# A change to a kernel

A Trainium2 kernel in raw Bass. Each change is traced through the code before it is run; then its result is given, and at the end why.

## The inputs

From the reference program:

~~~python
D_MODEL = 1024
BATCH = 1
SEQ = 256
DEPTH = 1
MEM_LEN = 256
N_BRANCH = 3
MIX_W = D_MODEL // 2
CONV_K = 3
SB_HEADS = 8
SB_HEAD_DIM = MIX_W // SB_HEADS
SB_BLOCK = 128
RET_HEADS = 4
RET_HEAD_DIM = MIX_W // RET_HEADS
RET_CHUNK = 128
XA_HEADS = 4
XA_HEAD_DIM = D_MODEL // XA_HEADS
D_FF = 4 * D_MODEL
ROPE_BASE = 10000.0
EPS = 1e-6
SPLIT_POINTS = tuple(MIX_W * i for i in range(1, 11))
IN_COLS = 10 * MIX_W + N_BRANCH * D_MODEL
DEPTH_2 = 2
N_A_LAYERS = DEPTH_2 // 2
N_B_LAYERS = DEPTH_2 - N_A_LAYERS
DN_ALPHA = (2 * DEPTH_2) ** 0.25
DN_BETA = (8 * DEPTH_2) ** -0.25
SSD_EXPAND = 2
SSD_D_INNER = SSD_EXPAND * D_MODEL
SSD_HEAD_DIM = 64
SSD_N_HEADS = SSD_D_INNER // SSD_HEAD_DIM
SSD_N_GROUPS = 8
SSD_HEADS_PER_GROUP = SSD_N_HEADS // SSD_N_GROUPS
SSD_D_STATE = 128
SSD_CONV = 4
SSD_CHUNK = 128
SSD_GN = SSD_N_GROUPS * SSD_D_STATE
SSD_CONV_DIM = SSD_D_INNER + 2 * SSD_GN
SSD_IN_DIM = 2 * SSD_D_INNER + 2 * SSD_GN + SSD_N_HEADS
SSD_DT_MIN = 0.001
def setup_inputs(seed=0):
    out = dict(first_inputs(seed))
    for name, value in second_inputs(seed + 1).items():
        if name != "x":
            out[name + "_2"] = value
    return out
def setup_inputs(seed=0):
    import zlib
    import numpy as np
    out = dict(_drawn_inputs(seed))
    spreads = {}
    factors = {'b_gate': 8.0,
     'conv_b': 5.17,
     'ret_norm_g': 8.0,
     'norm_xa_g': 8.0,
     'norm_mem_g': 8.0,
     'norm_mlp_g': 3.18,
     'ssd_conv_b_2': 5.761,
     'ssd_D_2': 3.034,
     'ssd_norm_g_2': 7.69,
     'kv_norm_g_2': 8.0,
     'q_norm_g_2': 8.0,
     'ffn_conv_b_2': 6.644}
    for name, (base, spread) in spreads.items():
        noise = np.random.default_rng([zlib.crc32(name.encode()), seed]).standard_normal(out[name].shape)
        drawn = base * np.exp(spread * noise) if base else spread * noise
        out[name] = __import__('jax').numpy.asarray(drawn.astype(out[name].dtype))
    for name, factor in factors.items():
        out[name] = (out[name] * factor).astype(out[name].dtype)
    return out
~~~

## The kernel

This version passes the check below. Parts that the changes do not touch are left out, as marked.

~~~python
import math
from contextlib import ExitStack
import concourse.bass as bass
import numpy as np
from concourse import mybir
F32 = mybir.dt.float32
F32R = mybir.dt.float32r
I32 = mybir.dt.int32
ALU = mybir.AluOpType
ACT = mybir.ActivationFunctionType
AX_X = mybir.AxisListType.X
P = 128
T = 256
NT = T // P
D = 1024
KD = D // P
MIX = D // 2
SB_HEADS, SB_DIM = 8, 64
RET_HEADS, RET_DIM = 4, 128
XA_HEADS, XA_DIM = 4, 256
D_FF = 4 * D
INNER = 2 * D
SSD_HEADS, SSD_P, SSD_GROUPS = 32, 64, 8
XBC = INNER + 2 * SSD_GROUPS * P
MLA_HEADS, NOPE, ROPE = 8, 128, 64
# ... lines 26 to 30 left out
TRI = 3 * P
SLOTS = 5
# ... lines 33 to 36 left out
SSD_UNITS, SSD_PER_UNIT = 16, 4
SSD_RING = 6
LEAD, LEAD_K = 2 * 256 + SSD_HEADS, (3, 3, 2)
BC_ORDER = (6, 7, 0, 1, 2, 3, 4, 5)
def ssd_steps():
    steps = [("none", 0)] * SSD_PER_UNIT
# ... lines 43 to 59 left out
    last = groups - 1
# ... lines 61 to 63 left out
C_IDENT, C_TRI, C_BIG, C_MASK, C_INVF, C_END = 0, 128, 256, 384, 768, 800
# ... lines 65 to 91 left out
class Plan:
    def __init__(self):
        self.units, self.at = [], {}
        self.drains, self.fills = [0] * 8, [0] * 8
        self.use = {}
# ... lines 97 to 99 left out
        self.at[key] = len(self.units)
        self.units.append((w.rearrange("(k p) n -> p k n", p=P)[:, k0:k0 + kt, c0:c0 + n], kt, n))
    def gemm(self, key, unit, bank=None):
# ... lines 103 to 105 left out
        self.use[key] = (bank, self.drains[bank], ("unit", self.at[unit]))
# ... lines 107 to 109 left out
        self.use[key] = (bank, self.drains[bank], ("fill", self.fills[bank]))
# ... lines 111 to 113 left out
        bank, self.turn = self.turn, (self.turn + 1) % 4
# ... lines 115 to 117 left out
        self.use[key] = (bank, self.drains[bank], (signal, value))
        self.drains[bank] += 1
    def sums(self, name, last, banks):
# ... lines 121 to 148 left out
def plan(w):
# ... lines 150 to 153 left out
    SQ, SK, SV, RET, CB, CC, CH, GATE = (MIX * j for j in (3, 4, 5, 6, 0, 1, 2, 10))
# ... lines 155 to 379 left out
def build(nc, w, out):
    plan_ = plan(w)
    use, at, units = plan_.use, plan_.at, plan_.units
    ctx = ExitStack()
    with ctx:
        def sb(name, shape, dt=F32):
            return ctx.enter_context(nc.sbuf_tensor(name, shape, dt))
        def sem(name):
            return ctx.enter_context(nc.semaphore(name))
# ... lines 389 to 392 left out
        h_both = sb("h_both", [P, 2, KD, T], F32R)
        h_hi, h_lo = h_both[:, 0], h_both[:, 1]
        r_hi, r_lo = sb("r_hi", [P, KD, T], F32R), sb("r_lo", [P, KD, T], F32R)
        cst = sb("cst", [P, C_END])
        pv = sb("pv", [P, 5 * P])
        row_dt, row_alog, row_d = sb("row_dt", [P, SSD_HEADS]), sb("row_alog", [P, SSD_HEADS]), sb("row_d", [P, SSD_HEADS])
        row_kv, row_q = sb("row_kv", [P, KV_RANK]), sb("row_q", [P, Q_RANK])
        rows = sb("rows", [P, 2, D])
        xn = sb("xn", [P, NT, D])
        bn = sb("bn", [P, 8, 2, 6])
        mv = sb("mv", [P, 8, 2])
        msq, ms, rstd, mhalf = (sb(n, [P, 8]) for n in ("msq", "ms", "rstd", "mhalf"))
        inv_ms = sb("inv_ms", [P, NT])
        nmx, rsum, rinv = (sb(n, [P, 2, 2]) for n in ("nmx", "rsum", "rinv"))
        ang, turns = sb("ang", [P, NT, 32]), sb("turns", [P, NT, 32])
        pos_i, pos_f = sb("pos_i", [P, NT], I32), sb("pos_f", [P, NT])
        cosm, sinm = sb("cosm", [P, NT, 32]), sb("sinm", [P, NT, 32])
# ... lines 410 to 418 stand in the diff
            n = int(np.prod(shape))
            assert off + n <= ARENA, (off, n)
            v = arena[:, off:off + n]
            if len(shape) == 2:
                v = v.rearrange("p (a b) -> p a b", a=shape[0])
            return v
        ident, tri, mask3, invf = cst[:, C_IDENT:C_TRI], cst[:, C_TRI:C_BIG], cst[:, C_MASK:C_INVF], cst[:, C_INVF:C_END]
        big2 = cst[:, C_BIG:C_MASK].unsqueeze(1).to_broadcast([P, 2, P])
# ... lines 427 to 449 left out
        xs = room(8320, NT, D)
# ... lines 451 to 457 left out
        fcv = [[room(5200 + 512 * (2 * b + x), 2, T) for x in range(2)] for b in range(2)]
        bcT, xsN, szN = room(0, 16, T), room(4096, NT, INNER), room(8192, NT, INNER)
        spad = [room(12288 + 520 * b, 2, T + 4) for b in range(2)]
# ... lines 461 to 467 stand in the diff
        qrT, krT, krN = room(9600, 4, T), room(6144, 2, T), room(10880, NT, P)
        mss = [room(11136 + TRI * b, TRI) for b in range(2)]
        mp = [room(11904 + TRI * b, TRI) for b in range(2)]
        mpT = [room(12672 + TRI * b, TRI) for b in range(2)]
        rtmp = room(13440, 4, 256)
        ftN = room(8192, NT, LEAD)
        psum = ctx.enter_context(nc.psum_tensor("psum", [P, 8, 512], F32))
        bank = [psum[:, i, :] for i in range(8)]
        landed = [sem(f"landed{i}") for i in range(SLOTS)]
        hi_split, lo_split = sem("hi_split"), sem("lo_split")
        hi_begun = sem("hi_begun")
        unit_used = sem("unit_used")
        bank_summed = sem("bank_summed")
        filled = [sem(f"filled{i}") for i in range(8)]
        drained = [sem(f"drained{i}") for i in range(8)]
        x_in = [sem(f"x_in{t}") for t in range(NT)]
        ident_in = sem("ident_in")
        cst_in, cst_a_in, pv_in = sem("cst_in"), sem("cst_a_in"), sem("pv_in")
        mem_in, small_in, pos_in = sem("mem_in"), sem("small_in"), sem("pos_in")
        row_in = [sem(f"row_in{s}") for s in range(2)]
        act_step, dve_step = sem("act_step"), sem("dve_step")
        pool_step = sem("pool_step")
        x_hi = sem("x_hi")
        conv_lo, merged_lo, up_lo, f_lo, f_tap = (sem(n) for n in ("conv_lo", "merged_lo", "up_lo", "f_lo", "f_tap"))
        g_mix_in, squared = sem("g_mix_in"), sem("squared")
        x_scaled = [sem(f"x_scaled{t}") for t in range(NT)]
        first_in, first_hi, zeroed = sem("first_in"), sem("first_hi"), sem("zeroed")
        ms_ready, rstd_ready = sem("ms_ready"), sem("rstd_ready")
        normed = sem("normed")
        row_landed = [sem(f"row_landed{i}") for i in range(SSD_RING)]
        rows_stored, row_masked, s_exp = sem("rows_stored"), sem("row_masked"), sem("s_exp")
        sb_ln, sb_l_ready, sb_exp, sb_a_ready, sb_av = (sem(n) for n in ("sb_ln", "sb_l_ready", "sb_exp", "sb_a_ready", "sb_av"))
        q_rot, rg_sig, ret_out, merged_done = (sem(n) for n in ("q_rot", "rg_sig", "ret_out", "merged_done"))
# ... lines 501 to 507 stand in the diff
        sin_arg, sin_done, stored = (sem(n) for n in ("sin_arg", "sin_done", "stored"))
        block = ctx.enter_context(nc.Block())
        def view(buf, kt, n):
            return buf[:, 0:kt * n].rearrange("p (k n) -> p k n", k=kt)
        def wait_bank(eng, key):
            b, _, (kind, n) = use[key]
            if kind == "unit":
                eng.wait_ge(unit_used, n + 1)
            elif kind == "fill":
                eng.wait_ge(filled[b], n + 1)
            else:
                eng.wait_ge({"sb_av": sb_av, "ssd_y": ssd_y, "m_o": m_o, "bank_summed": bank_summed}[kind], n)
            return bank[b]
        def wait_drained(eng, key):
            b, n, _ = use[key]
            eng.wait_ge(drained[b], n + 1)
        def wait_w(eng, h):
            if h % 4 == 3:
                wait_drained(eng, ("CB", h // 4))
# ... lines 527 to 532 left out
        for u, (src, kt, n) in enumerate(units):
            pieces = 1 if len(src.shape) == 3 else kt
            landings.append(16 * pieces + (landings[u - SLOTS] if u >= SLOTS else 0))
        group_power = []
        @block.sync
        def _(sp):
            x_tiles = w["x"][0].rearrange("(t p) n -> p t n", p=P)
            sp.dma_start(xn[:, 0, :], x_tiles[:, 0, :]).then_inc(x_in[0], 16)
            def decay_row(h):
# ... lines 542 to 553 stand in the diff
            for u, (src, kt, n) in enumerate(units):
                for h in rows_at.get(u, ()):
                    decay_row(h)
                if u == 1:
# ... lines 558 to 563 left out
                if u >= SLOTS:
                    sp.wait_ge(unit_used, u - SLOTS + 1)
                dst = view(raw[u % SLOTS], kt, n)
                if len(src.shape) == 3:
                    sp.dma_start(dst, src).then_inc(landed[u % SLOTS], 16)
                    continue
                for k in range(kt):
                    sp.dma_start(dst[:, k, :].rearrange("p (h c) -> p h c", h=src.shape[2]), src[:, k]).then_inc(landed[u % SLOTS], 16)
# ... lines 572 to 578 left out
        def _(pool):
            def row(slot, vector):
                pool.dma_start(rows[:, slot, :], vector.partition_broadcast(P)).then_inc(row_in[slot], 16)
# ... lines 582 to 629 left out
            after_norm(1)
            row(1, w["final_g"])
            rsqrt_tiles()
            after_norm(2)
# ... lines 634 to 645 stand in the diff
                    group_power.append(powers[0])
            rsqrt(4)
            group_power.append(powers[0])
            pool.wait_ge(ssd_y, SSD_HEADS)
# ... lines 650 to 666 left out
        def _(act):
            A = nc.scalar.activation
            steps, parts, nxt = [0], [0], [0]
            def mark(ins):
                ins.then_inc(act_step, 1)
                steps[0] += 1
            def chain(ins):
                mark(ins)
                act.wait_ge(act_step, steps[0])
            def split(u):
                _, kt, n = units[u]
                act.wait_ge(landed[u % SLOTS], landings[u])
                A(whi[u % SLOTS][:, 0:kt * n], raw[u % SLOTS][:, 0:kt * n], ACT.Copy).then_inc(hi_split, 1)
# ... lines 680 to 683 left out
            def hi_half(i):
# ... lines 685 to 687 left out
                A(whi[s][:, c], raw[s][:, c], ACT.Copy).then_inc(hi_split if i else hi_begun, 1)
                nxt[0] += i
            def part(dst, src):
                A(dst, src, ACT.Copy).then_inc(x_hi, 1)
# ... lines 692 to 694 left out
            def copy_bank(dst, key, src):
                b = wait_bank(act, key)
                A(dst, src(b), ACT.Copy).then_inc(drained[use[key][0]], 1)
# ... lines 698 to 700 left out
            def scaled_part_bank(dst, key, col):
                b = wait_bank(act, key)
                for ct in range(2):
                    A(dst[:, ct, :], b[:, T * ct:T * ct + T], ACT.Copy, scale=pv[:, col + ct:col + ct + 1]).then_inc(x_hi, 1)
                    parts[0] += 1
            act.dma_start(xn[:, 1, :], w["x"][0].rearrange("(t p) n -> p t n", p=P)[:, 1, :]).then_inc(x_in[1], 16)
            act.dma_start(ident, w["constants"][:, C_IDENT:C_TRI]).then_inc(ident_in, 16)
# ... lines 708 to 711 left out
            A(whi[0][:, 0:UNIT // 2], raw[0][:, 0:UNIT // 2], ACT.Copy).then_inc(first_hi, 1)
            act.wait_ge(rstd_ready, NT)
            for c in range(2):
                A(xs[:, 1, 512 * c:512 * c + 512], xn[:, 1, 512 * c:512 * c + 512], ACT.Copy, scale=rstd[:, 1:2]).then_inc(x_scaled[1], 1)
            act.wait_ge(landed[0], 16)
            A(whi[0][:, UNIT // 2:], raw[0][:, UNIT // 2:], ACT.Copy).then_inc(hi_split, 1)
# ... lines 718 to 723 left out
            for name in ("sq", "sk"):
                for j in range(2):
# ... lines 726 to 728 left out
                    else:
                        b = wait_bank(act, (name, j))
                        A(skT[0][0:64, 2 * j:2 * j + 2, :], pair(b)[0:64], ACT.Copy)
                        A(skT[1][64:P, 2 * j:2 * j + 2, :], pair(b)[64:P], ACT.Copy).then_inc(drained[use[(name, j)][0]], 1)
# ... lines 733 to 743 left out
            for k in range(14):
                if k:
                    hi()
                if k < SB_HEADS:
# ... lines 748 to 751 left out
                    A(t_, t_, ACT.Ln, bias=1.0).then_inc(sb_ln, 1)
                if k == 0:
                    hi()
                if 1 <= k <= SB_HEADS:
                    wait_drained(act, ("bet", k - 1))
                    a = sb_a[(k - 1) % 2]
                    A(a, a, ACT.Exp).then_inc(sb_exp, 1)
# ... lines 759 to 773 left out
            for n in range(3):
                for hf in range(2):
                    for g in range(3):
# ... lines 777 to 781 left out
                        if g < 2:
# ... lines 783 to 788 left out
                            A(sig[g][:, 1, :], b[:, T:2 * T], ACT.Sigmoid, bias=pv[:, col + 1:col + 2])\
                                .then_inc(drained[use[("gate", n, hf, g)][0]], 1)
# ... lines 791 to 817 left out
            for k in range(XA_HEADS + 3):
# ... lines 819 to 823 left out
                if 1 <= k <= XA_HEADS:
                    i = k - 1
                    b = wait_bank(act, ("xs", i))
                    act.wait_ge(xa_max, i + 1)
                    for t in range(NT):
                        e = A(xp[i % 2][:, t, :], b[:, T * t:T * t + T], ACT.Exp, bias=nmx[:, i % 2, t:t + 1],
                              scale=XA_DIM ** -0.5, accum_out=rsum[:, i % 2, t:t + 1])
                    e.then_inc(drained[use[("xs", i)][0]], 1)
# ... lines 832 to 840 left out
            def low_copy(dst, keys):
# ... lines 842 to 844 left out
                A(dst, psum[:, b0:b0 + 2, T:2 * T], ACT.Copy).then_inc(low_out, 1)
            def mlp_group(g):
                if g == MLP_GROUPS - 1:
                    b = wait_bank(act, ("up", g))
                    A(up_r[g % 3], pair(b), ACT.Relu).then_inc(drained[use[("up", g)][0]], 1)
# ... lines 850 to 854 left out
                A(r_hi[:, 2 * (g % 3):2 * (g % 3) + 2, :], up_s[g % 3], ACT.Copy).then_inc(x_hi, 1)
# ... lines 856 to 880 left out
            act.wait_ge(dt_sum, 1)
            chain(A(dtv[:, :, :], dtb[:, :, :], ACT.Abs))
            chain(A(dtv[:, :, :], dtv[:, :, :], ACT.Exp, scale=-1.0))
            A(dtv[:, :, :], dtv[:, :, :], ACT.Ln, bias=1.0).then_inc(dt_log, 1)
            act.wait_ge(small_in, 96)
            A(expa[:, :], row_alog[:, :], ACT.Exp).then_inc(dt_log, 1)
# ... lines 887 to 892 left out
            def xs_copy(j):
                copy_bank(xsN[:, :, 256 * j:256 * j + 256], ("xsN", j), pair)
            for m in range(16):
# ... lines 896 to 904 left out
                for ct in range(2):
                    A(scv[m % 2][:, ct, :], b[:, T * ct:T * ct + T], ACT.Identity, scale=pv[:, 96 + tile + ct:97 + tile + ct],
                      bias=pv[:, 520 + tile + ct:521 + tile + ct])
                A(spad[m % 2][:, :, 3:3 + T], pair(b), ACT.Copy).then_inc(drained[use[key][0]], 1)
                if m >= 10:
                    xs_copy(m - 10)
# ... lines 911 to 916 stand in the diff
                    for g in range(2):
                        y = yN[q % 2][:, t, 256 * g:256 * g + 256]
                        A(y, y, ACT.Copy, scale=rstd[:, 2 * t + g:2 * t + g + 1]).then_inc(y_done, 1)
# ... lines 920 to 927 stand in the diff
                        if u in (2, 4, 6, 8):
                            for t in range(NT):
                                key, c = ("zz", u // 2 - 1, t), MIX * (u // 2 - 1)
                                b = wait_bank(act, key)
                                A(szN[:, t, c:c + MIX], b[:, :], ACT.Tanh, scale=0.5).then_inc(z_tanh, 1)
                        if u < SSD_UNITS - 1:
                            hi_half(0)
                    if (u, n) == (0, 3):
                        decay(0)
# ... lines 937 to 942 stand in the diff
                            group_norm(h // 8 - 1)
                    if what == "scale":
                        for i in range(2):
# ... lines 946 to 954 left out
            def ffn_first(layer, g, x):
# ... lines 956 to 971 left out
                if direct:
                    A(fpad[p_][x][:, :, 2:2 + T], pair(b), ACT.Copy).then_inc(drained[use[("fu", layer, g, x)][0]], 1)
# ... lines 974 to 978 left out
            def ffn_part(layer, g):
                act.wait_ge(f_prod, 11 * layer + g + 1)
                A(r_hi[:, 2 * (g % 4):2 * (g % 4) + 2, :], fcv[g % 2][0], ACT.Copy).then_inc(x_hi, 1)
# ... lines 982 to 1052 left out
            A(krT[64:P, 1, :], b[64:P, 0:T], ACT.Copy).then_inc(drained[use[("latk", 1)][0]], 1)
# ... lines 1054 to 1082 left out
        def _(dve):
            V = nc.vector
            steps, parts, nxt, powers = [0], [0], [0], [0]
            lows = [0]
            def mark(ins):
                ins.then_inc(dve_step, 1)
                steps[0] += 1
            def chain(ins):
                mark(ins)
                dve.wait_ge(dve_step, steps[0])
# ... lines 1093 to 1102 left out
            def lo_piece(i):
# ... lines 1104 to 1106 left out
                ins = V.tensor_tensor(wlo[s][:, c], raw[s][:, c], whi[s][:, c].bitcast(F32), ALU.subtract)
# ... lines 1108 to 1110 left out
            def lo_half(i):
                if nxt[0] < n_units:
# ... lines 1113 to 1115 left out
                    else:
                        dve.wait_ge(hi_begun, nxt[0] - at[("zz", 0, 0)] - 1)
                    s, c = nxt[0] % SLOTS, slice(kt * n // 2 * i, kt * n // 2 * (i + 1))
                    ins = V.tensor_tensor(wlo[s][:, c], raw[s][:, c], whi[s][:, c].bitcast(F32), ALU.subtract)
# ... lines 1120 to 1126 left out
            def part_bank(lo_, hi_, key, tiles):
                b = wait_bank(dve, key)
                part(lo_[:, tiles, :], pair(b), hi_[:, tiles, :]).then_inc(drained[use[key][0]], 1)
# ... lines 1130 to 1135 left out
            def scaled_part_bank(lo_, hi_, key, tile, col):
# ... lines 1137 to 1139 left out
                for ct in range(2):
                    ins = V.scalar_tensor_tensor(lo_[:, tile + ct, :], b[:, T * ct:T * ct + T], pv[:, col + ct:col + ct + 1],
# ... lines 1142 to 1146 left out
            def done(key):
                return drained[use[key][0]]
# ... lines 1149 to 1206 left out
            def layer_norm(name, uses, alpha=ALPHA, lo_name=None, rms=False, piece=None):
# ... lines 1208 to 1215 left out
                def finish(t, after=None):
# ... lines 1217 to 1220 left out
                    def weigh(c):
                        key = name(c, t)
                        x_, b = xn[:, t, halves[c]], bank[use[key][0]][:, :]
                        if rms:
                            ins = V.tensor_tensor(x_, b, rows[:, 1, halves[c]], ALU.mult)
                        else:
                            ins = V.scalar_tensor_tensor(x_, b, mv[:, t, 0:1], rows[:, 0, halves[c]], ALU.subtract, ALU.mult)
                        ins.then_inc(done(key), 1)
                    def scale(c):
# ... lines 1230 to 1281 left out
            for i, half_rounded in enumerate((first_hi, hi_split)):
                dve.wait_ge(half_rounded, 1)
                c = slice(UNIT // 2 * i, UNIT // 2 * (i + 1))
                ins = V.tensor_tensor(wlo[0][:, c], raw[0][:, c], whi[0][:, c].bitcast(F32), ALU.subtract)
# ... lines 1286 to 1316 left out
            for k in range(14):
# ... lines 1318 to 1358 left out
                if k in (10, 11):
                    x_ = rN[k - 10]
                    for t in range(NT):
# ... lines 1362 to 1373 left out
                        dve.wait_ge(dve_step, steps[0])
                        V.tensor_tensor(x_[:, t, :], ropet[:, 0, :], ropet[:, 1, :], ALU.add).then_inc(q_rot, 1)
                if k in (12, 13):
                    j = k - 12
                    b = wait_bank(dve, ("cb", j))
                    V.tensor_tensor(ccT[j], ccT[j], pair(b), ALU.mult).then_inc(done(("cb", j)), 1)
                    part(r_lo[:, 2 * j:2 * j + 2, :], ccT[j], r_hi[:, 2 * j:2 * j + 2, :]).then_inc(conv_lo, 1)
            step = 0
            for n in range(3):
                for hf in range(2):
                    for g in range(3):
                        lo()
                        head = step - 2
                        if 0 <= head < RET_HEADS:
                            b = wait_bank(dve, ("rs", head))
                            V.tensor_tensor(rsT[head % 2], b[:, 0:TRI], ca[:, A_D3 + TRI * head:A_D3 + TRI * (head + 1)], ALU.mult)\
                                .then_inc(done(("rs", head)), 1)
                        if step == 6:
# ... lines 1392 to 1395 left out
                            dve.wait_ge(dve_step, steps[0])
# ... lines 1397 to 1399 left out
                        if step == 7:
                            wait_inverse(ret_inverse)
                            for t in range(NT):
# ... lines 1403 to 1406 left out
                                ins.then_inc(done(("ro", t)), 1)
# ... lines 1408 to 1414 left out
                        if step == 9:
                            dve.wait_ge(dve_step, steps[0])
# ... lines 1417 to 1421 left out
                        if g == 2:
                            for j in range(2):
# ... lines 1424 to 1430 left out
                                V.tensor_tensor(m if n == 0 else scaled[j], pair(b), sig[j], ALU.mult).then_inc(done(key), 1)
# ... lines 1432 to 1460 left out
            for k in range(XA_HEADS + 3):
# ... lines 1462 to 1464 left out
                if 1 <= k <= XA_HEADS:
                    i = k - 1
                    b = wait_bank(dve, ("xs", i))
# ... lines 1468 to 1471 left out
                    wait_drained(dve, ("xs", i))
# ... lines 1473 to 1480 left out
            def xa_sum(c, tiles):
                for t in tiles:
                    key, x_ = ("wxo", c, t), xn[:, t, halves[c]]
                    b = wait_bank(dve, key)
                    V.tensor_tensor(x_, x_, b[:, :], ALU.add).then_inc(done(key), 1)
# ... lines 1486 to 1500 left out
            def mean_squares():
                xa_stats(1)
                dve.wait_ge(dve_step, steps[0])
                for t in range(NT):
                    mark(V.bn_aggr(mv[:, t, :], bn[:, t, 0:2, :]))
                dve.wait_ge(dve_step, steps[0])
# ... lines 1507 to 1534 left out
            for b in range(2):
                mark(V.memset(spad[b][:, :, 0:3], 0.0))
            dve.wait_ge(dve_step, steps[0])
            for t in range(NT):
                wait_drained(dve, ("ft4", 1, t))
            V.tensor_tensor(dtb[:, :, :], ftN[:, :, 512:LEAD], row_dt[:, :].unsqueeze(1).to_broadcast([P, NT, SSD_HEADS]), ALU.add)\
                .then_inc(dt_sum, 1)
            lo()
            for m in range(16):
                if 2 <= m < 15:
                    lo()
                key = ("bc", BC_ORDER[m]) if m < 8 else ("xc", m - 8)
                tile = 16 + 2 * BC_ORDER[m] if m < 8 else 2 * (m - 8)
# ... lines 1548 to 1563 stand in the diff
                        y = scv[m % 2][:, ct, :]
                        ins = V.scalar_tensor_tensor(y, spad[m % 2][:, ct, tap:tap + T], pv[:, 32 * tap + tile + ct:32 * tap + tile + ct + 1],
                                                     y, ALU.mult, ALU.add)
                        if tap:
                            mark(ins)
                    if tap:
# ... lines 1570 to 1575 stand in the diff
                        V.scalar_tensor_tensor(dta[:, t, :], dtv[:, t, :], -1.0, expa[:, :], ALU.mult, ALU.mult).then_inc(dta_ready, 1)
            def prepare(q):
                hs, cols = slice(8 * q, 8 * q + 8), slice(MIX * q, MIX * q + MIX)
                for j in range(2):
                    wait_drained(dve, ("xsN", 2 * q + j))
                    if q >= 2:
                        wait_drained(dve, ("yT", 2 * (q - 2) + j))
                for t in range(NT):
                    x3 = xsN[:, t, cols].rearrange("p (h d) -> p h d", d=SSD_P)
                    y3 = yN[q % 2][:, t, :].rearrange("p (h d) -> p h d", d=SSD_P)
                    mark(V.tensor_tensor(y3, x3, row_d[:, hs].unsqueeze(2).to_broadcast([P, 8, SSD_P]), ALU.mult))
                dve.wait_ge(dve_step, steps[0])
# ... lines 1588 to 1593 stand in the diff
                V.tensor_tensor(y, y, pair(b), ALU.add).then_inc(done(("y", g)), 1)
            def gate(q):
                for g in range(2):
                    wait_drained(dve, ("y", 2 * q + g))
                for t in range(NT):
                    y = yN[q % 2][:, t, :]
                    wait_drained(dve, ("zz", q, t))
                    mark(V.tensor_tensor(y, y, szN[:, t, MIX * q:MIX * q + MIX], ALU.mult))
            def gate_half(q, g):
                wait_drained(dve, ("y", 2 * q + g))
                for t in range(NT):
                    wait_drained(dve, ("zz", q, t))
                y = yN[q % 2][:, :, 256 * g:256 * g + 256]
                mark(V.tensor_tensor(y, y, szN[:, :, MIX * q + 256 * g:MIX * q + 256 * g + 256], ALU.mult))
            def group_stats(q):
                dve.wait_ge(dve_step, steps[0])
                groups = [(2 * t + g, yN[q % 2][:, t, 256 * g:256 * g + 256]) for t in range(NT) for g in range(2)]
                for i, y in groups:
                    mark(V.bn_stats(bn[:, i, 0, :], y))
                dve.wait_ge(dve_step, steps[0])
                for i, y in groups:
                    mark(V.bn_aggr(mv[:, i, :], bn[:, i, 0:1, :]))
# ... lines 1616 to 1621 stand in the diff
                    if what == "tail":
                        lo_half(1)
                    if n == 3 and u < last_norm:
                        lo_half(0)
                    if n == 1 and 0 < u < last_norm:
                        lo_half(1)
                    if n == 2 and u in (2, 4, 6, 8):
                        for t in range(NT):
                            key, c = ("zz", u // 2 - 1, t), MIX * (u // 2 - 1)
                            dve.wait_ge(z_tanh, u - 2 + t + 1)
                            s = szN[:, t, c:c + MIX]
                            V.scalar_tensor_tensor(s, s, 1.0, bank[use[key][0]][:, :], ALU.add, ALU.mult).then_inc(done(key), 1)
                    q = h // 8
                    if what == "head":
                        if h > 8 and h % 8 == 2:
                            add_sums(2 * q - 1)
                            gate(q - 1)
                        if h > 8 and h % 8 == 3:
# ... lines 1640 to 1651 stand in the diff
                        add_sums(7)
                        gate_half(3, 1)
                        wait_inverse(group_stats(3))
                        for i in range(4):
# ... lines 1656 to 1660 left out
            def ffn_taps(layer, g, x):
# ... lines 1662 to 1666 left out
                for tap in (1, 0):
                    for ct in range(2):
# ... lines 1669 to 1671 left out
                        ins = V.scalar_tensor_tensor(y, fpad[g % 2][x][:, ct, tap:tap + T], pv[:, wcol:wcol + 1], y, ALU.mult, ALU.add)
# ... lines 1673 to 1698 left out
            def ffn_pads():
                for b in range(2):
                    for x in range(2):
                        V.memset(fpad[b][x][:, :, 0:2], 0.0).then_inc(dve_step, 1)
                        steps[0] += 1
                dve.wait_ge(dve_step, steps[0])
# ... lines 1705 to 1721 left out
            part(r_lo[:, 2, :], bank[use[("latq", 1)][0]][:, 0:T], r_hi[:, 2, :]).then_inc(done(("latq", 1)), 1)
# ... lines 1723 to 1729 left out
            def rotate(dst1, dst2, x1, x2, cos, sin, tmps):
                for o, a, b in zip(tmps, (x1, x2, x2, x1), (cos, sin, cos, sin)):
                    mark(V.tensor_tensor(o, a, b, ALU.mult))
                dve.wait_ge(dve_step, steps[0])
# ... lines 1734 to 1739 left out
            dve.wait_ge(dve_step, steps[0])
# ... lines 1741 to 1753 left out
            scale = (NOPE + ROPE) ** -0.5
            blocks = (slice(0, P), slice(P, TRI))
            def attend(k):
                if k < MLA_HEADS:
                    b = wait_bank(dve, ("ms", k))
                    V.scalar_tensor_tensor(mss[k % 2], b[:, 0:TRI], scale, mask3, ALU.mult, ALU.add).then_inc(done(("ms", k)), 1)
# ... lines 1760 to 1801 left out
        def _(pe):
            M = nc.tensor.matmul
            halves_normed = [0]
            def claim(key):
                b, n, _ = use[key]
                if n:
                    pe.wait_ge(drained[b], n)
                return bank[b]
# ... lines 1810 to 2111 left out
            def cross(k):
                if k < XA_HEADS:
                    b_unit(at[("xq", k)], r_hi, r_lo, one(("xq", k)), ready=None if k else xT_ready("h2"))
                if 1 <= k <= XA_HEADS:
# ... lines 2116 to 2122 left out
                    last.then_inc(fill(("xs", i)), 1)
# ... lines 2124 to 2286 left out
                half(1, 1, 1)
                return lambda: back(1)
            second_block = ssd_lead()
            for m, j in enumerate(BC_ORDER):
# ... lines 2291 to 2307 stand in the diff
                b = claim(("xsN", j))
                for t in range(NT):
                    for ct in range(2):
                        last = nc.tensor.transpose(b[:, T * t + P * ct:T * t + P * ct + P], sxT[j % 2][:, ct, P * t:P * t + P], ident)
                last.then_inc(fill(("xsN", j)), 1)
            for j in range(8):
# ... lines 2314 to 2341 stand in the diff
                if what == "yT":
                    q, j = h // 2, h % 2
                    pe.wait_ge(y_done, 4 * q + 4)
                    b = claim(("yT", h))
                    for ct in range(2):
                        for t in range(NT):
                            c = P * (2 * j + ct)
                            last = nc.tensor.transpose(b[:, T * ct + P * t:T * ct + P * t + P], yN[q % 2][:, t, c:c + P], ident)
# ... lines 2350 to 2352 left out
            for u in range(SSD_UNITS):
                c, k = u // 2, u % 2
                if c < 4:
                    if k == 0:
                        banks = [claim(("zz", c, t)) for t in range(NT)]
                    a_unit(at[("zz", c, k)], h_hi, h_lo, 4 * k, banks, k == 0, k == 1, between=lambda n: ssd_step(SSD_PER_UNIT * u + n))
# ... lines 2359 to 2465 left out
            def attend(k):
                if k < MLA_HEADS:
# ... lines 2468 to 2475 left out
                    M(b[:, P:TRI], qrT[:, k // 2, P:T], krT[:, k % 2, :], start=False, stop=True).then_inc(fill(("ms", k)), 1)
# ... lines 2477 to 2483 left out
                if k >= 3:
# ... lines 2485 to 2493 left out
                    M(o[:, P:T], vmN[:, 1, cs], mpT[i % 2][:, T:TRI], start=False, stop=True).then_inc(m_o, 1)
# ... lines 2495 to 2556 left out
~~~

## The check

Each version is built for the chip and then run in the instruction-level simulator with its race detector on. The run must end, and the outputs must be finite and agree with the reference within bounds. A version can fail by a data race, a semaphore race, a deadlock, NaN or inf, wrong values, a read of memory that it has not written, or a refusal by the build. The simulator fills memory that was never written with NaN and refuses most reads of bytes that still belong to an earlier tile.

## Change 1, to the kernel above

~~~diff
--- before.py
+++ after.py
@@ -410,9 +410,9 @@
         dtv, dta, dtb = (sb(n, [P, NT, SSD_HEADS]) for n in ("dtv", "dta", "dtb"))
         negcum = sb("negcum", [P, NT, 2, SSD_HEADS])
         expa = sb("expa", [P, SSD_HEADS])
-        crow = sb("crow", [SSD_HEADS, TRI])
+        crow = sb("crow", [SSD_HEADS, T])
         dec0 = sb("dec0", [P, TRI])
-        decay_rows = nc.dram_tensor("decay_rows", (SSD_HEADS, TRI), F32, kind="Internal").ap()
+        decay_rows = nc.dram_tensor("decay_rows", (SSD_HEADS, T), F32, kind="Internal").ap()
         ARENA = 15500
         arena = sb("arena", [P, ARENA])
         def room(off, *shape):
@@ -461,7 +461,11 @@
         scv = [room(13340 + 512 * b, 2, T) for b in range(2)]
         sxT = [room(14364 + 512 * b, 2, T) for b in range(2)]
         yN = [room(12288 + 1024 * b, NT, MIX) for b in range(2)]
-        dec = [dec0[:, :]] + [rows[:, 1, TRI * b:TRI * b + TRI] for b in range(2)] + [room(14336 + TRI * b, TRI) for b in range(3)]
+        dec = [rows[:, 1, T * b:T * b + T] for b in range(4)] + [room(14336 + T * b, T) for b in range(2)]
+        after = dec0[:, 0:P]
+        x_end = [dec0[:, 0:T], room(14848, T)]
+        cbT = [room(15104 + P * b, P) for b in range(2)]
+        to_end, since = negcum[:, 0, 1, :], negcum[:, 1, 1, :]
         knT, vmN, qnT = room(0, 8, T), room(2048, NT, D), room(4096, 8, T)
         cqN, ckvN = room(6144, NT, Q_RANK), room(6912, NT, KV_RANK + ROPE)
         qrN, qrot = room(7552, NT, MIX), room(8576, NT, MIX)
@@ -501,7 +505,9 @@
         xa_max, xa_p, up_sq = sem("xa_max"), sem("xa_p"), sem("up_sq")
         f_conv, f_silu, f_prod, f_last = (sem(n) for n in ("f_conv", "f_silu", "f_prod", "f_last"))
         low_out = sem("low_out")
-        dt_sum, dt_log, dta_ready, cum_row = sem("dt_sum"), sem("dt_log"), sem("dta_ready"), sem("cum_row")
+        dt_sum, dt_log, dta_ready = sem("dt_sum"), sem("dt_log"), sem("dta_ready")
+        factors_ready, cb_copied, x_end_ready, off_done, off_scaled = (
+            sem(n) for n in ("factors_ready", "cb_copied", "x_end_ready", "off_done", "off_scaled"))
         s_conv, s_silu, xdt_ready, s_w, ssd_y, y_done = (sem(n) for n in ("s_conv", "s_silu", "xdt_ready", "s_w", "ssd_y", "y_done"))
         z_tanh, sk_zeroed = sem("z_tanh"), sem("sk_zeroed")
         lat_ready, q_roped, m_max, m_exp, m_p, m_o = (sem(n) for n in ("lat_ready", "q_roped", "m_max", "m_exp", "m_p", "m_o"))
@@ -542,12 +548,12 @@
                 if h == 0:
                     sp.wait_ge(rows_stored, 16)
                     sp.wait_ge(normed, 12)
-                elif h == 3:
+                elif h == 4:
                     wait_bank(sp, ("xsN", 7))
                 elif h >= SSD_RING:
                     sp.wait_ge(ssd_y, h - SSD_RING + 1)
                 sp.dma_start(dec[h % SSD_RING], decay_rows[h, :].partition_broadcast(P)).then_inc(row_landed[h % SSD_RING], 16)
-            rows_at = {at[("zz", 0, 0)] + SLOTS - 1: [0, 1, 2], at[("zz", 0, 1)] + SLOTS: [3, 4, 5]}
+            rows_at = {at[("zz", 0, 0)] + SLOTS - 1: [0, 1, 2, 3], at[("zz", 0, 1)] + SLOTS: [4, 5]}
             for n, (what, h) in enumerate(SSD_STEPS):
                 if what == "head" and 2 <= h < SSD_HEADS - SSD_RING + 2:
                     rows_at.setdefault(at[("zz", 0, 0)] + SLOTS + n // SSD_PER_UNIT, []).append(h + SSD_RING - 2)
@@ -634,12 +640,12 @@
             row(0, w["ln_mix_g_2"][0])
             rsqrt_tiles()
             after_norm(3)
-            pool.wait_ge(cum_row, 1)
+            wait_drained(pool, "cumT")
             pool.dma_start(decay_rows[:, :], crow[:, :]).then_inc(rows_stored, 16)
             for h in range(SSD_HEADS):
                 pool.wait_ge(row_landed[h % SSD_RING], 16 * (h // SSD_RING + 1))
                 d = dec[h % SSD_RING]
-                diagonal = d.rearrange("p (a t) -> p a t", a=3)[:, 0:3:2, :]
+                diagonal = d.rearrange("p (a t) -> p a t", a=2)
                 nc.gpsimd.tensor_tensor(diagonal, diagonal, big2, ALU.add).then_inc(row_masked, 1)
                 if h > 8 and h % 8 == 4:
                     rsqrt(4)
@@ -911,6 +917,14 @@
             ssd_silu(15)
             xs_copy(6)
             nc.scalar.preload_act_table_set("exp_and_others")
+            wait_drained(act, "cum")
+            A(to_end, to_end, ACT.Exp).then_inc(factors_ready, 1)
+            A(since, negcum[:, 1, 0, :], ACT.Exp, scale=-1.0).then_inc(factors_ready, 1)
+            def copy_scores(g):
+                b = wait_bank(act, ("CB", g))
+                if g >= 2:
+                    act.wait_ge(off_done, g - 1)
+                A(cbT[g % 2], b[:, P:T], ACT.Copy).then_inc(cb_copied, 1)
             def group_norm(q):
                 act.wait_ge(rstd_ready, group_power[q])
                 for t in range(NT):
@@ -920,8 +934,8 @@
             def decay(h):
                 act.wait_ge(row_masked, h + 1)
                 d = dec[h % SSD_RING]
-                A(d[:, 0:T], d[:, 0:T], ACT.Exp, bias=negcum[:, 0, 0, h:h + 1])
-                A(d[:, T:TRI], d[:, T:TRI], ACT.Exp, bias=negcum[:, 1, 0, h:h + 1]).then_inc(s_exp, 1)
+                A(d[:, 0:P], d[:, 0:P], ACT.Exp, bias=negcum[:, 0, 0, h:h + 1])
+                A(d[:, P:T], d[:, P:T], ACT.Exp, bias=negcum[:, 1, 0, h:h + 1]).then_inc(s_exp, 1)
             for u in range(SSD_UNITS):
                 for n, (what, h) in enumerate(SSD_STEPS[SSD_PER_UNIT * u:SSD_PER_UNIT * (u + 1)]):
                     if n == 1:
@@ -937,6 +951,8 @@
                     if n == 3 and u < SSD_UNITS - 1:
                         hi_half(1)
                     if what == "head":
+                        if h % 4 == 0:
+                            copy_scores(h // 4)
                         if h > 0:
                             decay(h)
                         if h > 8 and h % 8 == 4:
@@ -1548,16 +1564,11 @@
                 if m == 5:
                     b = wait_bank(dve, "cum")
                     sums = b[:, 0:2 * SSD_HEADS].rearrange("p (t h) -> p t h", t=NT)
-                    V.tensor_scalar(negcum[:, :, :, :], sums.unsqueeze(2).to_broadcast([P, NT, 2, SSD_HEADS]), -1.0, None, ALU.mult)\
-                        .then_inc(done("cum"), 1)
+                    V.tensor_copy(to_end, b[:, 2 * SSD_HEADS:3 * SSD_HEADS])
+                    V.tensor_scalar(negcum[:, :, 0, :], sums, -1.0, None, ALU.mult).then_inc(done("cum"), 1)
                 if m == 7:
                     b = wait_bank(dve, "cumT")
-                    H = SSD_HEADS
-                    mark(V.tensor_scalar(crow[:, 0:P], b[0:H, 0:P], -1.0, None, ALU.mult))
-                    V.tensor_scalar(crow[:, 2 * P:TRI], b[0:H, P:2 * P], -1.0, None, ALU.mult).then_inc(done("cumT"), 1)
-                    dve.wait_ge(dve_step, steps[0])
-                    wait_drained(dve, "cumT")
-                    V.tensor_scalar(crow[:, P:2 * P], crow[:, 2 * P:TRI], crow[:, P - 1:P], None, ALU.add).then_inc(cum_row, 1)
+                    V.tensor_scalar(crow[:, :], b[0:SSD_HEADS, 0:T], -1.0, None, ALU.mult).then_inc(done("cumT"), 1)
                 wait_drained(dve, key)
                 for tap in (2, 1, 0):
                     for ct in range(2):
@@ -1570,6 +1581,7 @@
                         dve.wait_ge(dve_step, steps[0])
                 ins.then_inc(s_conv, 1)
                 if m == 0:
+                    V.tensor_scalar(after, tri, -1.0, 1.0, ALU.mult, ALU.add).then_inc(dta_ready, 1)
                     dve.wait_ge(dt_log, 2)
                     chain(V.scalar_tensor_tensor(dtv[:, :, :], dtb[:, :, :], 0.0, dtv[:, :, :], ALU.max, ALU.add))
                     for t in range(NT):
@@ -1588,6 +1600,21 @@
                 for t in range(NT):
                     x3 = xsN[:, t, cols].rearrange("p (h d) -> p h d", d=SSD_P)
                     V.tensor_tensor(x3, x3, dtv[:, t, hs].unsqueeze(2).to_broadcast([P, 8, SSD_P]), ALU.mult).then_inc(xdt_ready, 1)
+            def scale_to_end(g):
+                dve.wait_ge(xdt_ready, 2 * (g // 2) + 2)
+                dve.wait_ge(factors_ready, 2)
+                if g == 1:
+                    wait_bank(dve, ("xsN", 7))
+                if g >= 2:
+                    dve.wait_ge(off_done, g - 1)
+                heads = slice(4 * g, 4 * g + 4)
+                V.tensor_tensor(x_end[g % 2].rearrange("p (h d) -> p h d", d=SSD_P),
+                                xsN[:, 0, 256 * g:256 * g + 256].rearrange("p (h d) -> p h d", d=SSD_P),
+                                to_end[:, heads].unsqueeze(2).to_broadcast([P, 4, SSD_P]), ALU.mult).then_inc(x_end_ready, 1)
+            def scale_off(g):
+                dve.wait_ge(off_done, g + 1)
+                y = bank[use[("y", g)][0]][:, T:2 * T].rearrange("p (h d) -> p h d", d=SSD_P)
+                V.tensor_tensor(y, y, since[:, 4 * g:4 * g + 4].unsqueeze(2).to_broadcast([P, 4, SSD_P]), ALU.mult).then_inc(off_scaled, 1)
             def add_sums(g):
                 y = yN[g // 2 % 2][:, :, 256 * (g % 2):256 * (g % 2) + 256]
                 b = wait_bank(dve, ("y", g))
@@ -1616,6 +1643,7 @@
                 return inverse(4, 4 * LN_EPS, True)
             dve.wait_ge(s_conv, 16)
             prepare(0)
+            scale_to_end(0)
             last_norm = [what for what, _ in SSD_STEPS].index("tail") // SSD_PER_UNIT
             for u in range(SSD_UNITS):
                 for n, (what, h) in enumerate(SSD_STEPS[SSD_PER_UNIT * u:SSD_PER_UNIT * (u + 1)]):
@@ -1640,12 +1668,17 @@
                             group_stats(q - 1)
                         dve.wait_ge(s_exp, h + 1)
                         b = wait_bank(dve, ("CB", h // 4))
-                        V.tensor_tensor(dec[h % SSD_RING], dec[h % SSD_RING], b[:, 0:TRI], ALU.mult)\
+                        d = dec[h % SSD_RING].rearrange("p (a t) -> p a t", a=2)
+                        V.tensor_tensor(d, d, b[:, 0:2 * T].rearrange("p (a t) -> p a t", a=2)[:, :, 0:P], ALU.mult)\
                             .then_inc(done(("CB", h // 4)) if h % 4 == 3 else s_w, 1)
+                        if h % 4 == 1:
+                            scale_off(h // 4)
                         if h % 8 == 6:
                             add_sums(2 * q)
                         if h % 8 == 7 and q < 3:
                             prepare(q + 1)
+                        if h % 4 == 3 and h < SSD_HEADS - 1:
+                            scale_to_end(h // 4 + 1)
                         if h == SSD_HEADS - 1:
                             gate_half(3, 0)
                     if what == "tail":
@@ -2291,17 +2324,18 @@
                 if m >= 2:
                     b_unit(at[("bc", j)], h_hi, h_lo, one(("bc", j)), ready=(lambda k: second_block() if k == 3 else None) if m == 2 else None)
                 if m == 4:
-                    pe.wait_ge(dta_ready, 2)
+                    pe.wait_ge(dta_ready, 3)
                     pe.wait_ge(cst_in, 16)
                     b = claim("cum")
                     for t in range(NT):
-                        last = M(b[:, SSD_HEADS * t:SSD_HEADS * (t + 1)], tri, dta[:, t, :], start=True, stop=True)
+                        M(b[:, SSD_HEADS * t:SSD_HEADS * (t + 1)], tri, dta[:, t, :], start=True, stop=True)
+                    last = M(b[:, 2 * SSD_HEADS:3 * SSD_HEADS], after, dta[:, 0, :], start=True, stop=True)
                     last.then_inc(fill("cum"), 1)
                 if m == 7:
                     wait_drained(pe, "cum")
                     b = claim("cumT")
                     for t in range(NT):
-                        last = nc.tensor.transpose(b[0:2 * SSD_HEADS, P * t:P * t + P], negcum[:, t, :, :].rearrange("p a h -> p (a h)"), ident)
+                        last = nc.tensor.transpose(b[0:SSD_HEADS, P * t:P * t + P], negcum[:, t, 0, :], ident)
                     last.then_inc(fill("cumT"), 1)
             def xs_transpose(j):
                 pe.wait_ge(s_silu, 9 + j)
@@ -2314,28 +2348,35 @@
                 b_unit(at[("xc", j)], h_hi, h_lo, one(("xc", j)),
                        between=(lambda c: xs_transpose(j - 2) if c == 1 else None) if j >= 2 else None)
             xs_transpose(6)
-            y_bank, so_banks = [], []
+            y_bank, y_next, so_banks = [], [], []
             def ssd_scores(g):
                 b = claim(("CB", g))
                 M(b[:, 0:T], bcT[:, g, 0:P], bcT[:, 8 + g, :], start=True, stop=True)
                 M(b[:, T:TRI], bcT[:, g, P:T], bcT[:, 8 + g, P:T], start=True, stop=True).then_inc(fill(("CB", g)), 1)
+            def ssd_off(g):
+                pe.wait_ge(cb_copied, g + 1)
+                pe.wait_ge(x_end_ready, g + 1)
+                y_next[:] = [claim(("y", g))]
+                M(y_next[0][:, T:2 * T], cbT[g % 2], x_end[g % 2], start=True, stop=True).then_inc(off_done, 1)
             def ssd_y_of(h):
                 wait_w(pe, h)
                 xs = slice(SSD_P * h, SSD_P * h + SSD_P)
                 if h % 8 == 0:
                     pe.wait_ge(xdt_ready, 2 * (h // 8) + 2)
                 if h % 4 == 0:
-                    y_bank[:] = [claim(("y", h // 4))]
+                    y_bank[:] = y_next
+                    pe.wait_ge(off_scaled, h // 4 + 1)
                 y_0, y_1 = [y_bank[0][:, T * t + SSD_P * (h % 4):T * t + SSD_P * (h % 4) + SSD_P] for t in range(NT)]
                 s = dec[h % SSD_RING]
                 M(y_0, s[:, 0:P], xsN[:, 0, xs], start=True, stop=True)
-                M(y_1, s[:, P:T], xsN[:, 0, xs], start=True, stop=False)
-                M(y_1, s[:, T:TRI], xsN[:, 1, xs], start=False, stop=True).then_inc(ssd_y, 1)
+                M(y_1, s[:, P:T], xsN[:, 1, xs], start=False, stop=True, skip_group_check=True).then_inc(ssd_y, 1)
             def ssd_step(n):
                 what, h = SSD_STEPS[n]
                 if what == "head":
                     if h >= 2:
                         ssd_y_of(h - 2)
+                    if h % 4 == 0:
+                        ssd_off(h // 4)
                 if what == "tail":
                     ssd_y_of(SSD_HEADS - 2)
                     ssd_y_of(SSD_HEADS - 1)
~~~

### Trace

**1. The diff, hunk by hunk.**
- `crow`, `decay_rows`: 384 columns become 256.
- `dec`: four slots in `rows[:, 1]` (0..1023), two in the arena (14336..14847). New views: `after` and `x_end[0]` in `dec0`, `x_end[1]` at 14848..15103, `cbT` at 15104..15359. `to_end` and `since` sit in `negcum[:, t, 1, :]`.
- Semaphores: `cum_row` is removed; `factors_ready`, `cb_copied`, `x_end_ready`, `off_done`, `off_scaled` are added.
- SP: rows 0..3 are issued early; row 4 waits for `("xsN", 7)`.
- Pool: waits for the drain of `cumT`; the mask covers both 128-column blocks.
- ACT: exponentials of the factors, `copy_scores(g)`, `decay` on 128-column blocks.
- DVE: simpler `cum` and `cumT`, `after`, `scale_to_end`, `scale_off`, a strided product with the CB bank.
- PE: a third `cum` matmul, a narrower transpose, `ssd_off`, and `y_1` with one matmul that has `start=False`.

**2. Factors.** `after = 1 - tri`. If `tri[k, m]` is 1 for k ≤ m, `after` selects k > m, so columns 64..95 of the cum bank hold the decay left to the end of chunk 0. `to_end` takes the exponential of that. `since` is `Exp` of `-1 * negcum[:, 1, 0, :]`, the decay since the start of chunk 1. The algebra is right. The three cum matmuls start separate groups and accumulate nothing, so their clearing of each other's bits is harmless.

**3. Order of the factors.** Can ACT overwrite `negcum` too early? `to_end` and `since` occupy index 1 of the third axis; the PE transpose and the `decay` biases read index 0. ACT waits with `wait_drained(act, "cum")`, and the increment sits on the later of the two DVE instructions, so both writes are issued on one FIFO queue ahead of that signal. `dta_ready` rises once for `after` and twice in the t loop; PE waits for 3. Which DVE wait covers the DMA of `tri` before `after` is computed is left out; no conclusion rests on that.

**4. Row layout.** `crow[:, :]` takes 32 rows of 256 from the transpose, whose output now has 32 partitions. `V.tensor_scalar(crow...)` carries the drain increment and Pool waits for it, replacing `cum_row`. Each decay row is 256 wide and the mask view `a=2` gives two 128-wide blocks, matching `big2`. Slots: rows 0..3 fill 4·256 = 1024 columns of `rows[:, 1]`, behind `normed`; rows 4 and 5 overlay `sxT` and wait for the last transpose. Row 6 waits for `ssd_y` ≥ 1. These close.

**5. Overlays for `x_end` and `cbT`.** `sxT[1]` covers 14876..15387 and overlaps `x_end[1]` and both `cbT`. DVE has `if g == 1: wait_bank(dve, ("xsN", 7))`. For `cbT[0]`, ACT's copy needs the seventh transpose to be complete; the position of `xs_copy(7)` on the ACT queue is left out. `x_end[0]` overlays `after`, whose reader finished before `cum` was filled, on which `factors_ready` depends. The end, 15360, is inside 15500.

**6. Reuse.** `x_end[g % 2]` and `cbT[g % 2]` are rewritten for g = 2 only after `off_done` ≥ 1, the matmul of g = 0. For g = 7 the value is 6, group 5. Correct parity. Also `xdt_ready` ≥ 2·(g//2)+2 places the read after the in-place dt scaling.

**7. Deadlock.** At head 4g PE waits for `cb_copied` g+1 (ACT, head 4g) and `x_end_ready` g+1 (DVE, end of head 4g−1). DVE at head 4g+1 waits for `off_done` g+1; PE at head 4g+2 waits for `off_scaled` g+1. For g = 1: heads 4, 3, 5, 6, no cycle. Claiming y(g) two heads earlier would deadlock if all y groups shared one bank, since y(g−1) drains at DVE head 4g+2; with two, y(g−2) drains at 4g−2. The bank list is left out.

**8. Bank sharing on CB.** `copy_scores(g)` on ACT and the DVE product read the same CB bank. For h > 0, `decay(h)` follows the copy on ACT, and DVE waits for `s_exp` h+1. For h = 0 `decay(0)` runs at `(0, 3)`, before head 0, so DVE may read while ACT copies. Two reads do not change bytes, but the Trainium skill's PSUM page counts reads against reads as a collision. Whether the race detector flags read pairs is not shown. This is possible, and depends on timing.

**9. Score product.** `b[:, 0:2*T]` viewed as a=2 and cut to 0:P gives columns 0..127 and 256..383: the two diagonal blocks. `cbT` takes 128..255, chunk 0 against chunk 1. Correct. One PSUM input per DVE instruction, also in `scale_off`.

**10. The sum in the y bank.** `ssd_off(g)` writes columns 256..511 with `start=True`, setting those bits; `scale_off` scales them in place. Does the bit survive until `y_1` adds? For h = 0, the next PE writes are `M(y_0, s[:, 0:P], xsN[:, 0, xs], start=True, stop=True)` on columns 0..63, then `M(y_1, s[:, P:T], xsN[:, 1, xs], start=False, ...)` on 256..319. Both lie in one 2 KiB bank (512 fp32) and all four quadrants. The Trainium skill's PSUM page states that a first matmul clears the bits of the entire bank over the quadrants it writes, not just its own columns. So `y_0` clears the bits at 256..511, data intact. `y_1` finds them clear and overwrites.

**11. Later heads.** For h = 1, `y_0` at 64..127 clears again, and `y_1` at 320..383 overwrites its off term. The same holds for h = 2, 3 and every group up to h = 31. The earlier code had `y_1` start its own group immediately before its second matmul, so no `start=True` came between. `skip_group_check=True` sets no bit. `add_sums` then reads finite values lacking the whole chunk 0 to chunk 1 contribution.

**12. Weighing.** The loss in steps 10 and 11 is certain on every schedule: all 32 heads lose their inter-chunk term for tokens 128..255. The CB read pair of step 8 is only possible. No NaN arises, because every overwritten column gets a finite product. The forecast is wrong finite values.

Verdict before the run: it gives wrong values (chance of passing: 10 in 100).

### Result

The version failed with a data race.

~~~text
PsumBankConflict: PSUM bank conflict (core 0): DVE READ(psum) and the earlier Activation READ(psum) both use PSUM bank 0, partitions 0-31, and nothing orders them: the earlier instruction is Activation instruction #386 and engine DVE is only synchronized with Activation instructions through #383.
Prior Instruction I-1460 : ACT Activation wait:S[filled0]>=2 out=[dt.float32@arena_set+15104:[[15500, 128], [1, 128]]] in=[dt.float32@psum_set+128:[[4096, 128], [1, 128]], 0, 1, 0] func=ActivationFunctionType.Copy  update:S[cb_copied]++1
Current Instruction I-3575 : DVE TensorTensor wait:S[filled0]>=2 out=[dt.float32@rows_set+1024:[[2048, 128], [1, 256]]] in=[dt.float32@rows_set+1024:[[2048, 128], [1, 256]], dt.float32@psum_set:[[4096, 128], [256, 2], [1, 128]]] op=AluOpType.mult  update:S[s_w]++1
~~~

## Trying a fix

Step 8 found it: I-1460 is `copy_scores(0)` (ACT #386), I-3575 the head 0 product in bank 0, and DVE knows ACT only through #383. DVE must wait for `cb_copied`. Steps 10 and 11 hold too, so `y_0` must not clear the bits.

~~~diff
--- before.py
+++ after.py
@@ -1668,4 +1668,5 @@
                             group_stats(q - 1)
                         dve.wait_ge(s_exp, h + 1)
+                        dve.wait_ge(cb_copied, h // 4 + 1)
                         b = wait_bank(dve, ("CB", h // 4))
                         d = dec[h % SSD_RING].rearrange("p (a t) -> p a t", a=2)
@@ -2369,5 +2370,5 @@
                 y_0, y_1 = [y_bank[0][:, T * t + SSD_P * (h % 4):T * t + SSD_P * (h % 4) + SSD_P] for t in range(NT)]
                 s = dec[h % SSD_RING]
-                M(y_0, s[:, 0:P], xsN[:, 0, xs], start=True, stop=True)
+                M(y_0, s[:, 0:P], xsN[:, 0, xs], start=False, stop=True, skip_group_check=True)
                 M(y_1, s[:, P:T], xsN[:, 1, xs], start=False, stop=True, skip_group_check=True).then_inc(ssd_y, 1)
             def ssd_step(n):
~~~

The copy of group g now precedes the first product on its bank, and ACT reaches it without needing that product, so no cycle forms. `ssd_off` alone clears the bank's bits: each `y_0` then overwrites fresh columns and each `y_1` adds to the scaled term. The skipped group check fits deliberately shared groups. The left-out bank plan, with y claimed earlier than before, is the main remaining risk. Chance of passing: 80 in 100.

The patched version passed the check.

The run confirms both hunks together; neither was run alone, and the patched version was not run on a chip. The wait cures the conflict by naming the copy's own increment. Only head 0 lacked that order: from head 1 on, `s_exp` already covers the copy, so there the wait is redundant and adds no order. The overlap of the two reads of group 0 is given up. That the bank plan was a risk is a guess at left-out lines.

## Why change 1 failed

The rule is in the message and on the Trainium skill's PSUM page: ScalarE and VectorE may not access one bank and quadrant at once, reads included. Before the change the printed lines had no ACT copy of the CB scores. For the second fault the rule is that one `start=True` clears the written-bits of the entire bank over the quadrants it writes. On a chip the kernel would go wrong if the reads overlapped (not run here): the page measured `PSUM_COLLISION` and wrong data for colliding readers.

The trace in hindsight. Step 8 found the pair and the order behind it, then weighed it wrongly. "Two reads do not change bytes" is beside the point: the page says colliding readers mostly receive wrong data. "Possible, and depends on timing" is false for this check, which objects when nothing orders the accesses. The printed code decided it: `decay(0)` stands before head 0, and the product waits only for `s_exp` and the bank's fill. That the race detector flags read pairs was indeed not shown before the run; the message shows that it does. Step 12 then ranked a later fault first.

Steps 10 and 11 described a second fault that follows from the PSUM page; its effect alone was not run. In step 5 the "seventh transpose" must be read as `xs_transpose(7)`, the eighth: it is the last one that reads `sxT[1]`, which `cbT[0]` overlays.

To carry over. When a change gives a second engine a read of a PSUM bank, check on every trip, the first included, that the two reads are ordered one way or the other, directly or through other engines, by a wait that counts an increment made only once the earlier read is complete, such as one on the read itself or on a later compute instruction of its engine, not one on a bare trailing nop. An unordered pair of reads in one bank and quadrant is already a conflict, ahead of any wrong values later on.
